# A change to a kernel

A Trainium2 kernel in Tile for eight cores. Each change is traced through the code before it is run; then its result is given, and at the end why.

## The inputs

From the reference program:

~~~python
D_MODEL = 1024
BATCH = 1
SEQ = 1024
DEPTH = 1
N_META = 16
BLK = 128
WINDOW = 128
ROPE_THETA = 10000.0
EPS = 1e-6
NEG_INF = -1e30
SWA_HQ = 8
SWA_HKV = 2
SWA_G = SWA_HQ // SWA_HKV
SWA_DH = 64
DIFF_H = 8
DIFF_DQ = 32
DIFF_DV = 2 * DIFF_DQ
IN_WIDTHS = (SWA_HQ * SWA_DH, SWA_HKV * SWA_DH, SWA_HKV * SWA_DH,
             DIFF_H * 2 * DIFF_DQ, DIFF_H * 2 * DIFF_DQ, DIFF_H * DIFF_DV)
IN_WIDTH = 2304
MIX_WIDTH = SWA_HQ * SWA_DH + DIFF_H * DIFF_DV
N_EXPERTS = 32
TOP_K = 4
D_FF = D_MODEL
SWIGLU_LIMIT = 7.0
SWIGLU_ALPHA = 1.702
MOE_BLK = 128
kernel_name = "hymba_swa_sink_diffattn_gptoss_moe"
_drawn_inputs = setup_float32
def setup_float32(seed: int = 0) -> dict:
    key = jax.random.key(0)
    ks = jax.random.split(key, 24)
    f32 = jnp.float32
    def nrm(k, shape, s):
        return jax.random.normal(k, shape, f32) * s
    def gain(k, shape):
        return 1.0 + 0.05 * jax.random.normal(k, shape, f32)
    return {
        "x": nrm(ks[0], (BATCH, SEQ, D_MODEL), 1.0),
        "meta_tokens": nrm(ks[1], (N_META, D_MODEL), 1.0),
        "g_attn": gain(ks[2], (DEPTH, D_MODEL)),
        "w_in": nrm(ks[3], (DEPTH, D_MODEL, IN_WIDTH), D_MODEL ** -0.5),
        "g_q_swa": gain(ks[4], (DEPTH, SWA_DH)),
        "g_k_swa": gain(ks[5], (DEPTH, SWA_DH)),
        "g_q_diff": gain(ks[6], (DEPTH, DIFF_DQ)),
        "g_k_diff": gain(ks[7], (DEPTH, DIFF_DQ)),
        "sink_swa": nrm(ks[8], (DEPTH, SWA_HQ), 0.5),
        "lambda_q1": nrm(ks[9], (DEPTH, DIFF_DQ), 0.1),
        "lambda_k1": nrm(ks[10], (DEPTH, DIFF_DQ), 0.1),
        "lambda_q2": nrm(ks[11], (DEPTH, DIFF_DQ), 0.1),
        "lambda_k2": nrm(ks[12], (DEPTH, DIFF_DQ), 0.1),
        "g_diff_head": gain(ks[13], (DEPTH, DIFF_DV)),
        "w_out": nrm(ks[14], (DEPTH, MIX_WIDTH, D_MODEL), MIX_WIDTH ** -0.5),
        "g_ffn": gain(ks[15], (DEPTH, D_MODEL)),
        "w_router": nrm(ks[16], (DEPTH, D_MODEL, N_EXPERTS), D_MODEL ** -0.5),
        "b_router": nrm(ks[17], (DEPTH, N_EXPERTS), 0.01),
        "w_mlp1": nrm(ks[18], (DEPTH, N_EXPERTS, D_MODEL, 2 * D_FF), D_MODEL ** -0.5),
        "b_mlp1": nrm(ks[19], (DEPTH, N_EXPERTS, 2 * D_FF), 0.02),
        "w_mlp2": nrm(ks[20], (DEPTH, N_EXPERTS, D_FF, D_MODEL), D_FF ** -0.5),
        "b_mlp2": nrm(ks[21], (DEPTH, N_EXPERTS, D_MODEL), 0.02),
    }
def setup_float32(seed=0):
    import zlib
    import numpy as np
    out = dict(_drawn_inputs(seed))
    spreads = {}
    factors = {'g_q_swa': 5.522,
     'g_k_swa': 3.717,
     'sink_swa': 8.0,
     'lambda_q2': 3.492,
     'b_mlp1': 5.73,
     'b_mlp2': 6.584}
    for name, (base, spread) in spreads.items():
        noise = np.random.default_rng([zlib.crc32(name.encode()), seed]).standard_normal(out[name].shape)
        drawn = base * np.exp(spread * noise) if base else spread * noise
        out[name] = __import__('jax').numpy.asarray(drawn.astype(out[name].dtype))
    for name, factor in factors.items():
        out[name] = (out[name] * factor).astype(out[name].dtype)
    return out
def setup_inputs():
    return {k: jnp.asarray(v).astype(jnp.bfloat16) for k, v in setup_float32(0).items()}
~~~

## The kernel

This version passes the check below. Parts that the changes do not touch are left out, as marked.

~~~python
import math
import numpy as np
import ml_dtypes
import concourse.bass as bass
from concourse import mybir
F32 = mybir.dt.float32
F16 = mybir.dt.float16
BF16 = mybir.dt.bfloat16
I32 = mybir.dt.int32
U32 = mybir.dt.uint32
OP = mybir.AluOpType
ACTF = mybir.ActivationFunctionType
AX = mybir.AxisListType.X
EPS = 1e-6
T = 1024
D = 1024
W = 256
GROUP = [list(range(8))]
def input_shard_spec():
    e8 = ("core_a", "core_b", "hbm")
    return {"sink_swa": (None, e8)}
def _rope_tables():
    pos = np.zeros(1088, np.float32)
    pos[:1024] = 16 + np.arange(1024)
    pos[1024:1040] = np.arange(16)
    pos[1056:1072] = np.arange(16)
    out = np.zeros((1088, 2, 48), np.float32)
    for off, d in ((0, 32), (16, 64)):
        inv = (10000.0 ** (-np.arange(0, d, 2, dtype=np.float32) / np.float32(d))).astype(np.float32)
        ang = pos[:, None] * inv[None, :]
        out[:, 0, off:off + d // 2] = np.cos(ang.astype(np.float64))
        out[:, 1, off:off + d // 2] = np.sin(ang.astype(np.float64))
    return out.reshape(1088, 96)
def _bc(ap, shape):
    return ap.broadcast_to(shape)
def kernel(tc, ins, outs):
    nc = tc.nc
    A = lambda k: ins[k][:]
    x = ins["x"][0]
    meta = ins["meta_tokens"][:, :]
    w_in = ins["w_in"][0]
    w_out = ins["w_out"][0]
    ident = np.eye(128, dtype=np.float32)
    ii, jj = np.meshgrid(np.arange(128), np.arange(128), indexing="ij")
    c_bf = np.concatenate(
        [ident, np.where(jj >= ii, 0.0, -1e30), np.where(jj <= ii, 0.0, -1e30),
         np.broadcast_to(np.arange(256.0), (128, 256))], axis=1
    ).astype(ml_dtypes.bfloat16)
    c_16 = np.concatenate(
        [ident, (ii < jj).astype(np.float32), np.broadcast_to(np.arange(128, dtype=np.float32), (128, 128)),
         np.ones((128, 128), np.float32), np.broadcast_to((4 * (np.arange(128) // 3) + 1 + np.arange(128) % 3)[:, None], (128, 128))],
        axis=1,
    ).astype(np.float16)
    own = np.zeros((8, 128, 72), np.float32)
    for c in range(8):
        own[c, :, c] = 1.0
        own[c, :, 8 + 4 * c] = 1.0
        own[c, :, 40 + 4 * c + 1] = 1.0
    ei = np.arange(32)
    keyc = np.concatenate([31.0 - ei, np.zeros(32)])
    reset = np.zeros((1, 32), np.float32)
    reset[0, :27] = np.where(np.arange(27) % 9 == 0, 0.0, 1.0)
    tokid = (np.arange(8)[None, None, :] * 128 + np.arange(128)[:, None, None] + np.zeros((1, 4, 1))).reshape(128, 32)
    c_32 = np.concatenate(
        [np.broadcast_to(reset.reshape(1, 32), (128, 32)), tokid,
         1024.0 + np.arange(128)[:, None], np.full((128, 64), -0.5), np.broadcast_to(np.arange(32.0), (128, 32)),
         1024.0 + np.arange(128)[:, None] + 128.0 * (np.arange(8)[None, :] % 2),
         np.broadcast_to(keyc, (128, 64)), np.eye(128, 32)],
        axis=1,
    ).astype(np.float32)
    d_rope = nc.inline_tensor(_rope_tables(), name="c_rope")
    d_bf = nc.inline_tensor(c_bf, name="c_bf")
    d_16 = nc.inline_tensor(c_16, name="c_16")
    d_32 = nc.inline_tensor(c_32, name="c_32")
    d_own = nc.inline_tensor(own.reshape(1024, 72), name="c_own")
    vall = nc.dram_tensor("vall", [T, D], F16)
    acc = nc.dram_tensor("acc", [T + 128, D], F16)
    acc2 = [nc.dram_tensor(f"acc2_{h}", [T + 256, 512], F16) for h in range(2)]
    gated = nc.dram_tensor("gated", [1, 64], F16)
    pid = nc.sync.partition_id()
    per = tc.alloc_tile_pool(name="per", bufs=1)
    wps = [tc.alloc_tile_pool(name="wp0", bufs=1, side="right")]
    def ptile(shape, dt, name):
        return per.tile(shape, dt, name=name)
    cbf = ptile([128, 640], BF16, "cbf")
    c16 = ptile([128, 640], F16, "c16")
    c32 = ptile([128, 32 + 32 + 1 + 64 + 32 + 8 + 64 + 32], F32, "c32")
    cown = ptile([128, 72], F32, "cown")
    idb, mprev, mnext, iota256 = cbf[:, 0:128], cbf[:, 128:256], cbf[:, 256:384], cbf[:, 384:640]
    id16, tri16, iota16, ones16 = c16[:, 0:128], c16[:, 128:256], c16[:, 256:384], c16[:, 384:512]
    didx16 = c16[:, 512:640]
    creset, ctok, cdump = c32[:, 0:32], c32[:, 32:64], c32[:, 64:65]
    cmh, ciota, cdump8 = c32[:, 65:129], c32[:, 129:161], c32[:, 161:169]
    ckey, cid32 = c32[:, 169:233], c32[:, 233:265]
    ctok16 = ptile([128, 32], F16, "ctok16")
    vecT = ptile([128, 8], F32, "vecT")
    x_own = ptile([128, D], BF16, "x_own")
    h_sb = ptile([128, D], F32, "h_sb")
    wr = ptile([128, 8, 32], BF16, "wr")
    br = ptile([1, 32], BF16, "br")
    gffn = ptile([128, D], BF16, "gffn")
    mixT = ptile([128, 8, 128], F16, "mixT")
    mixR = ptile([128, 8, 128], F16, "mixR")
    atp = tc.alloc_tile_pool(name="atp", bufs=1)
    ap1 = tc.alloc_tile_pool(name="ap1", bufs=1)
    ap2 = tc.alloc_tile_pool(name="ap2", bufs=2)
    psA = tc.alloc_tile_pool(name="psA", bufs=1, space=bass.MemoryType.PSUM)
    class Queue:
        last = None
        def dma_start(self, **kw):
            if self.last is None:
                r = nc.sync.dma_start(**kw)
            else:
                with tc.issue_after(self.last):
                    r = nc.sync.dma_start(**kw)
            self.last = r.ins
            return r
    sy = Queue()
    sy.dma_start(out=x_own[:], in_=x[bass.ds(pid * 128, 128), :])
    sy.dma_start(out=cbf[:], in_=d_bf[:, :])
    vrow = ap1.tile([8, 128], BF16, name="vrow")
    sy.dma_start(out=vrow[:], in_=A("g_attn").rearrange("o (t p) -> (o t) p", p=128))
    wcol = ap1.tile([128, 8, 2304], BF16, name="wcol")
    def load_cols(c0, n):
        sy.dma_start(out=wcol[:, :, c0:c0 + n], in_=w_in[:, c0:c0 + n].rearrange("(t p) f -> p t f", p=128))
    load_cols(0, 768)
    rope = ap1.tile([128, 2, 48], F32, name="rope")
    sy.dma_start(out=rope[:].rearrange("p a b -> p (a b)"), in_=d_rope[bass.ds(pid * 128, 128), :])
    ropem = ap1.tile([48, 2, 48], F32, name="ropem")
    sy.dma_start(out=ropem[:].rearrange("p a b -> p (a b)"), in_=d_rope[1024:1072, :])
    grow = ap1.tile([128, 192], BF16, name="grow")
    for dst, k, n in ((0, "g_q_diff", 32), (32, "g_q_swa", 64), (96, "g_k_diff", 32), (128, "g_k_swa", 64)):
        sy.dma_start(out=grow[:, dst:dst + n], in_=ins[k][0].partition_broadcast(128))
    xm = ap1.tile([48, D], BF16, name="xm")
    nc.gpsimd.memset(xm[:], 0.0)
    sy.dma_start(out=xm[0:16, :], in_=meta)
    sy.dma_start(out=xm[32:48, :], in_=meta)
    load_cols(768, 512)
    load_cols(1280, 512)
    sy.dma_start(out=c16[:], in_=d_16[:, :])
    load_cols(1792, 512)
    kv = pid // 4
    wm = ap1.tile([128, 8, 256], BF16, name="wm")
    for dst, off in ((0, pid * 64 + 1280), (64, kv * 64 + 512), (128, pid * 64 + 1792), (192, kv * 64 + 640)):
        sy.dma_start(out=wm[:, :, dst:dst + 64], in_=w_in[:, bass.ds(off, 64)].rearrange("(t p) f -> p t f", p=128))
    lamb = ap1.tile([128, 4, 32], BF16, name="lamb")
    for i, k in enumerate(("lambda_q1", "lambda_k1", "lambda_q2", "lambda_k2")):
        sy.dma_start(out=lamb[:, i, :], in_=ins[k][0].partition_broadcast(128))
    gdh = ap1.tile([128, 1], BF16, name="gdh")
    nc.gpsimd.memset(gdh[:], 1.0)
    sy.dma_start(out=gdh[64:128, :], in_=ins["g_diff_head"][0].unsqueeze(1))
    ghs = ap1.tile([128, 1], F32, name="ghs")
    nc.gpsimd.memset(ghs[:], 1.0)
    nc.gpsimd.memset(ghs[64:128, :], 1.0 - (0.8 - 0.6 * math.exp(-0.3 * 0)))
    sinkb = ap1.tile([128, 1], BF16, name="sinkb")
    sy.dma_start(out=sinkb[:], in_=ins["sink_swa"][0].partition_broadcast(128))
    sy.dma_start(out=c32[:], in_=d_32[:, :])
    sy.dma_start(out=cown[:], in_=d_own[bass.ds(pid * 128, 128), :])
    def load_bias(ev, tag="brow"):
        brow = wps[0].tile([24, 128], BF16, name=tag, bufs=2 if tag == "brow" else 1)
        sy.dma_start(out=brow[0:16, :], in_=ins["b_mlp1"][0, bass.ds(ev, 1), :].rearrange("e (t p) -> (e t) p", p=128))
        sy.dma_start(out=brow[16:24, :], in_=ins["b_mlp2"][0, bass.ds(ev, 1), :].rearrange("e (t p) -> (e t) p", p=128))
        return brow
    def gate(src, col):
        sy.dma_start(out=gated[0:1, col:col + 8], in_=src)
    prev = []
    def pace(paced):
        if paced and len(prev) > 1:
            gate(prev[-2], 24)
    def load_w1(b, ev, q, paced=True):
        w = wps[b].tile([128, 2, 8, 256], BF16, name=f"w1_{q}")
        pace(paced)
        for hf in range(2):
            c0 = hf * 1024 + q * 256
            sy.dma_start(out=w[:, hf], in_=ins["w_mlp1"][0, bass.ds(ev, 1), :, c0:c0 + 256].rearrange("e (t p) f -> p (e t) f", p=128))
        prev.append(w[0:1, 1, 0, 0:8].bitcast(F16))
        return w
    def load_w2(b, ev, q, paced=True):
        w = wps[b].tile([128, 8, 512], BF16, name=f"w2_{q}")
        pace(paced)
        sy.dma_start(out=w[:], in_=ins["w_mlp2"][0, bass.ds(ev, 1), :, q * 512:(q + 1) * 512].rearrange("e (t p) f -> p (e t) f", p=128))
        prev.append(w[0:1, 0, 0:8].bitcast(F16))
        return w
    def load_expert(b, ev, paced=True, tag="brow"):
        w1 = [load_w1(b, ev, q, paced) for q in range(4)]
        return load_bias(ev, tag), w1, [load_w2(b, ev, q, paced) for q in range(2)]
    wex = ([load_bias(pid * 4)], [load_w1(0, pid * 4, 0, False)], [])
    send = atp.tile([128, 8, 386], F16, name="send")
    recv = atp.tile([128, 8, 386], F16, name="recv")
    QT = atp.tile([128, 1024], F16, name="QT")
    KZ = atp.tile([128, 3, 1024], F16, name="KZ")
    KM = atp.tile([128, 48], F16, name="KM")
    KaM = atp.tile([128, 16], F16, name="KaM")
    vm = atp.tile([48, 129], F16, name="vm")
    zt = per.tile([128, D], F16, name="zt")
# ... lines 196 to 202 left out
    vps = psA.tile([128, 512], BF16, name="vps", tag="t")
    nc.tensor.transpose(vps[:, 0:8], vrow[:], idb[0:8, 0:8])
    nc.vector.tensor_copy(vecT[:], vps[:, 0:8])
    ssx = ap1.tile([128, 2], F32, name="ssx")
    def x_terms(xt, n, col, tag):
        junk = ap1.tile([128, D], F16, name="junk")
        nc.scalar.activation(junk[:n], xt[:n, :], ACTF.Square, accum_out=ssx[:n, col:col + 1])
        pt = psA.tile([128, 8, 128], BF16, name="pt", tag="t")
        for dt in range(8):
            nc.tensor.transpose(pt[:, dt, 0:n], xt[:n, dt * 128:(dt + 1) * 128], idb[:n, :n])
        full = ap1.tile([128, 8, n], F32, name=f"xf{tag}")
        nc.vector.tensor_tensor(full[:], pt[:, :, 0:n], _bc(vecT[:].unsqueeze(2), [128, 8, n]), OP.mult)
        hi = ap1.tile([128, 8, n], F16, name=f"xh{tag}")
        nc.scalar.copy(hi[:], full[:])
        lo = ap1.tile([128, 8, n], F16, name=f"xl{tag}")
        nc.vector.tensor_tensor(lo[:], full[:], hi[:], OP.subtract)
        sx2 = ap1.tile([128, 3], F32, name=f"sx{tag}")
# ... lines 220 to 225 left out
    def tables(rp, n, tag):
        tcs = ap1.tile([n, 2, 192], F32, name=f"tcs{tag}")
        for base in (0, 96):
            for off, fo, hf in ((0, 0, 16), (32, 16, 32)):
                b = base + off
                g = grow[:n, b:b + 2 * hf].rearrange("p (b d) -> p b d", d=hf)
                nc.gpsimd.tensor_tensor(tcs[:, 0, b:b + 2 * hf].rearrange("p (b d) -> p b d", d=hf), g,
# ... lines 233 to 235 left out
        t16 = ap1.tile([n, 2, 192], F16, name=f"t16{tag}")
# ... lines 237 to 240 left out
    def norm_rope(src, n, nh, hd, sxr, tcs, tb, outs_):
        eng = nc.gpsimd if n == 128 else nc.vector
        sq = ap2.tile([128, 512], F32, name="sq")[:].rearrange("p (h d) -> p h d", d=hd)
        nc.scalar.activation(sq[:n, :nh], src, ACTF.Square)
        ss = ap2.tile([128, 16], F32, name="ss")
        nc.vector.tensor_reduce(ss[:n, :nh], sq[:n, :nh], axis=AX, op=OP.add)
        nc.scalar.activation(ss[:n, :nh], ss[:n, :nh], ACTF.Sqrt, bias=sxr[:n, 0:1], scale=1.0 / hd)
        nc.vector.reciprocal(ss[:n, :nh], ss[:n, :nh])
        et = F16 if hd == 32 else F32
        tcs = tcs[1 if hd == 32 else 0]
        eng = nc.vector if hd == 32 else eng
        qn = ap2.tile([128, 512], et, name=f"qn{hd}")[:].rearrange("p (h d) -> p h d", d=hd)
        nc.vector.tensor_tensor(qn[:n, :nh], src, _bc(ss[:n, :nh].unsqueeze(2), [n, nh, hd]), OP.mult)
        hf = hd // 2
        t2 = ap2.tile([128, 512], et, name=f"t2{hd}")[:].rearrange("p (h d) -> p h d", d=hd)
# ... lines 256 to 258 left out
        t1 = ap2.tile([128, 512], et, name=f"t1{hd}")[:].rearrange("p (h d) -> p h d", d=hd)
        nc.vector.tensor_tensor(t1[:n, :nh], qn[:n, :nh], _bc(tcs[:, 0, tb:tb + hd].unsqueeze(1), [n, nh, hd]), OP.mult)
        outs_(t1, t2)
    def proj(c0, n, terms):
        pp = psA.tile([128, 512], F32, name="pp", tag="g", bufs=3)
        ops = [(t, dt) for t in terms for dt in range(8)]
        for i, (t, dt) in enumerate(ops):
            nc.tensor.matmul(pp[:, 0:n], t[:, dt, :], wcol[:, dt, c0:c0 + n], start=i == 0, stop=i == len(ops) - 1)
        return pp
# ... lines 268 to 271 left out
    def put_ka(t1, t2):
        b4 = lambda t: _bc(t[:, 0:2, :].unsqueeze(2), [128, 2, 4, 64])
        nc.vector.tensor_tensor(send[:, :, 192:256].rearrange("p (k r) d -> p k r d", r=4), b4(t1), b4(t2), OP.add)
# ... lines 275 to 287 left out
    nc.scalar.activation(send[:, :, 256:320], p_vd[:].rearrange("p (h d) -> p h d", d=64), ACTF.Copy, scale=sxx[:, 2:3])
    with tc.collective(replica_groups=GROUP, shared_outs=[recv[:]], sems=1) as cc:
        cc.remote_dma_broadcast_einops(recv[:], send[:], remote_sem=cc.sems[0], rearrange="R p S f -> S p R f")
        cc.wait_inc(cc.sems[0], 16, acquire=[recv[:]])
    mh, ml, sxm = x_terms(xm, 48, 1, "m")
    pm = psA.tile([48, 256], F32, name="pm", tag="m")
    for i, (t, dt) in enumerate([(t, dt) for t in (mh, ml) for dt in range(8)]):
        pm_last = nc.tensor.matmul(pm[:], t[:, dt, :], wm[:, dt, :], start=i == 0, stop=i == 15)
    kmt = ap1.tile([48, 128], F16, name="kmt")
# ... lines 297 to 304 left out
    kmp = psA.tile([128, 48], F16, name="kmp", tag="m")
# ... lines 306 to 309 left out
    warm = psA.tile([128, 512], F32, name="warm", tag="g", bufs=3)
# ... lines 311 to 313 left out
    gvec = atp.tile([128, 1], F32, name="gvec")
    lprod = ap1.tile([128, 2, 32], F32, name="lprod")
    lv = lamb[:].rearrange("p (a b) d -> p a b d", b=2)
    nc.vector.tensor_tensor(lprod[:], lv[:, :, 0, :], lv[:, :, 1, :], OP.mult)
    lsum = ap1.tile([128, 2], F32, name="lsum")
    nc.vector.tensor_reduce(lsum[:], lprod[:], axis=AX, op=OP.add)
    lexp = ap1.tile([128, 2], F32, name="lexp")
    with tc.issue_after(meta_last.ins):
        nc.scalar.activation(lexp[:], lsum[:], ACTF.Exp)
    nlam = atp.tile([128, 1], F32, name="nlam")
# ... lines 324 to 327 left out
    sinkf = atp.tile([128, 2], F32, name="sinkf")
    nc.vector.tensor_copy(sinkf[:, 0:1], sinkb[:])
    nc.vector.tensor_scalar(sinkf[:, 1:2], sinkb[:], -1.0, None, OP.mult)
    def gate(src, col):
        sy.dma_start(out=gated[0:1, col:col + 8], in_=src)
    gb = ap1.tile([128, 4], F32, name="gb")
# ... lines 334 to 336 left out
    qsc = atp.tile([128, 1], F32, name="qsc")
    unsafe = atp.tile([128, 1], I32, name="unsafe")
    nc.gpsimd.memset(qsc[:], 1.0)
    nc.vector.tensor_scalar(qsc[0:64, :], gb[0:64, 2:3], 10.0 * 32 ** -0.5, None, OP.is_le)
    nc.vector.tensor_scalar(unsafe[:], gb[:, 2:3], 10.0 * 32 ** -0.5, None, OP.is_gt)
    ap2.release()
    ap1.release()
    psA.release()
    wps.append(tc.alloc_tile_pool(name="wp1", bufs=1, side="right"))
    wop = tc.alloc_tile_pool(name="wop", bufs=1, side="right")
    wo = wop.tile([128, 8, D], BF16, name="wo")
# ... lines 348 to 354 left out
    for q in range(1, 4):
        wex[1].append(load_w1(0, pid * 4, q, False))
    for q in range(2):
        wex[2].append(load_w2(0, pid * 4, q, False))
    for j in range(9):
        sy.dma_start(out=acc[j * 128:(j + 1) * 128, :], in_=zt[:])
    ap1 = tc.alloc_tile_pool(name="ap1b", bufs=1)
    ap2 = tc.alloc_tile_pool(name="ap2b", bufs=2)
    psA = tc.alloc_tile_pool(name="psA2", bufs=1, space=bass.MemoryType.PSUM)
    nc.gpsimd.tensor_copy(ctok16[:], ctok)
    mixed = atp.tile([128, 8, 128], F16, name="mixed")
    negM = atp.tile([128, 8], F32, name="negM")
    rsum = ap1.tile([128, 8], F32, name="rsum")
    esink = ap1.tile([128, 8], F32, name="esink")
    for half in range(2):
        js = slice(half * 512, half * 512 + 512)
        tq = psA.tile([128, 4, 128], F16, name="tq", tag="o", bufs=2)
        tk = psA.tile([128, 4, 128], F16, name="tk", tag="st"[half])
# ... lines 373 to 380 left out
    def swa(j):
        s_ps = psA.tile([128, 512], F32, name="s_ps", tag="s")
# ... lines 383 to 386 left out
        for b in range(nb):
            m = mprev if lo + b < j else mnext if lo + b > j else None
            if m is not None:
                nc.tensor.matmul(s_ps[:, b * 128:(b + 1) * 128], idb, m, start=True, stop=False)
# ... lines 391 to 393 left out
        mx = ap2.tile([128, 1], F32, name="mx")
        nc.vector.tensor_reduce(mx[:], s_ps[:, 0:nk + 16], axis=AX, op=OP.max)
        nc.vector.tensor_scalar(negM[:, j:j + 1], mx[:], -0.125, sinkf[:, 1:2], OP.mult, OP.min)
        P = ap2.tile([128, 401], F16, name="P")
# ... lines 398 to 400 left out
        t_ps = psA.tile([128, 4, 128], F16, name="t_ps", tag="t")
# ... lines 402 to 404 left out
        PTs = ap2.tile([128, 4, 128], F16, name="PTs")
        nc.vector.tensor_copy(PTs[:, 0:nb, :], t_ps[:, 0:nb, :])
        nc.vector.tensor_copy(PTs[0:16, 3, :], t_ps[0:16, 3, :])
        o_ps = psA.tile([128, 64], F32, name="o_ps", tag="t")
# ... lines 409 to 411 left out
        den = ap2.tile([128, 1], F32, name="den")
# ... lines 413 to 415 left out
    for c in range(2):
        qs = slice(c * 512, (c + 1) * 512)
        PT = ap2.tile([128, 8, 2, 512], F16, name="PT")
        ov = [psA.tile([128, 4, 65], F32, name="o2", tag="o", bufs=2) for part in range(2)]
        def pv(kt):
            for part in range(2):
                for qt in range(4):
                    nc.tensor.matmul(ov[part][:, qt, :], PT[:, kt, part, qt * 128:(qt + 1) * 128], recv[:, kt, 256:321],
                                     start=False, stop=kt == 7, skip_group_check=True)
        stm = psA.tile([128, 2, 512], F32, name="stm", tag="big", bufs=2)
        nc.tensor.matmul(stm[0:48, 0, :], KM[:], QT[:, qs], start=True, stop=True)
        PTm = ap2.tile([48, 512], F16, name="PTm")
        nc.scalar.activation(PTm[:], stm[0:48, 0, :], ACTF.Exp, scale=32 ** -0.5)
        for kt in range(8):
            st = psA.tile([128, 2, 512], F32, name="st", tag="big", bufs=2)
# ... lines 431 to 433 left out
            if kt == 0:
                for part in range(2):
                    for qt in range(4):
                        nc.tensor.matmul(ov[part][:, qt, :], PTm[part * 32:part * 32 + 16, qt * 128:(qt + 1) * 128],
                                         vm[part * 32:part * 32 + 16, 0:65], start=qt == 0, stop=False,
                                         skip_group_check=True)
            else:
                pv(kt - 1)
            if kt % 2 == 0:
                swa(c * 4 + kt // 2)
        pv(7)
        if c == 1:
            wst = psA.tile([128, 2, 512], F32, name="wst", tag="big", bufs=2)
            for _ in range(9):
                nc.tensor.matmul(wst[:, 0, :], id16, PT[:, 7, 1, :], start=True, stop=True)
        rc = ap2.tile([128, 2, 4], F32, name="rc")
# ... lines 450 to 452 left out
        od = ap2.tile([128, 2, 4, 64], F32, name="od")
# ... lines 454 to 457 left out
        vs = ap2.tile([128, 4], F32, name="vs")
# ... lines 459 to 463 left out
    with tc.If(redo > 0):
        for j in range(8):
            ob = ap2.tile([128, 2, 64], F32, name="ob")
            fqp = psA.tile([128, 128], F16, name="fqp", tag="t")
            nc.tensor.transpose(fqp[:], recv[:, j, 0:128], id16)
            q = ap2.tile([128, 128], F16, name="fq")
            nc.vector.tensor_copy(q[:], fqp[:])
            for part in range(2):
                fs = psA.tile([128, 2, 512], F32, name="fs", tag="big", bufs=2)
                fm = psA.tile([128, 16], F32, name="fm", tag="s")
# ... lines 474 to 476 left out
                mx3 = ap2.tile([128, 4], F32, name="mx3")
# ... lines 478 to 481 left out
                fP = ap2.tile([128, 1040], F16, name="fP")
# ... lines 483 to 488 left out
                fT = psA.tile([128, 8, 128], F16, name="fT", tag="t")
                fTm = psA.tile([16, 128], F16, name="fTm", tag="s")
# ... lines 491 to 493 left out
                fS = ap2.tile([128, 8, 128], F16, name="fS")
                fSm = ap2.tile([16, 128], F16, name="fSm")
                nc.vector.tensor_copy(fS[:], fT[:])
                nc.vector.tensor_copy(fSm[:], fTm[:])
                fo = psA.tile([128, 64], F32, name="fo", tag="o", bufs=2)
# ... lines 499 to 505 left out
            vr = ap2.tile([128, 1], F32, name="vr")
# ... lines 507 to 511 left out
    for c in range(2):
        mt = psA.tile([128, 4, 128], F16, name="mt", tag="st"[c])
        for qt in range(4):
            nc.tensor.transpose(mt[:, qt, :], mixed[:, c * 4 + qt, :], id16)
        nc.vector.tensor_scalar(mixT[:, c * 4:c * 4 + 4, :], mt[:], gvec[:], None, OP.mult)
    with tc.collective(replica_groups=GROUP, shared_outs=[mixR[:]], sems=1) as cc:
        cc.remote_dma_broadcast_einops(mixR[:], mixT[:], remote_sem=cc.sems[0], rearrange="R p S f -> S p R f")
        cc.wait_inc(cc.sems[0], 16, acquire=[mixR[:]])
    psA.release()
    ap2.release()
    ap1.release()
    atp.release()
    bp1 = tc.alloc_tile_pool(name="bp1", bufs=1)
    psM = tc.alloc_tile_pool(name="psM", bufs=1, space=bass.MemoryType.PSUM)
    mps = [psM.tile([128, 512], F32, name=f"mp{i}") for i in range(4)]
    yps = [psM.tile([128, 512], F32, name=f"yp{i}") for i in range(2)]
    for i in range(4):
        nc.tensor.matmul((mps[2], yps[0], yps[1], mps[3])[i][:], id16, c16[:, 0:512], start=True, stop=True)
    junk2 = bp1.tile([128, 512], F16, name="junk2")
    ssh = bp1.tile([128, 4], F32, name="ssh")
    v16 = bp1.tile([128, D], F16, name="v16")
# ... lines 533 to 541 left out
    vtp = psM.tile([128, 8, 128], F16, name="vtp", tag="bp", bufs=2)
    vT = bp1.tile([128, 8, 128], F16, name="vT")
# ... lines 544 to 553 left out
    Gall = bp1.tile([128, 8, 32], F32, name="Gall")
    rcv = [bp1.tile([128, 8, 512], F16, name=f"rcv{h}") for h in range(2)]
# ... lines 556 to 558 left out
    with tc.collective(replica_groups=GROUP, shared_outs=[rcv[0][:], rcv[1][:], Gall[:]], sems=3) as cc:
        def send_v(h):
            cc.remote_dma_broadcast_einops(rcv[h][:], v16[:, h * 512:(h + 1) * 512], remote_sem=cc.sems[h], repeat="R p f -> S p R f")
        send_v(0)
        lg = bp1.tile([128, 32], F32, name="lg")
        nc.vector.tensor_copy(lg[:], lgp)
        top = bp1.tile([128, 8], F32, name="top")
        tix = bp1.tile([128, 8], U32, name="tix")
        nc.vector.max_with_indices(top[:], tix[:], lg[:])
        ntop = bp1.tile([128, 1], F32, name="ntop")
        nc.vector.tensor_scalar(ntop[:], top[:, 0:1], -1.0, None, OP.mult)
        ex = bp1.tile([128, 32], F32, name="ex")
        nc.scalar.activation(ex[:], lg[:], ACTF.Exp, bias=ntop[:])
        tixf = bp1.tile([128, 4], F32, name="tixf")
        nc.vector.tensor_copy(tixf[:], tix[:, 0:4])
        sel = bp1.tile([128, 4, 32], F32, name="sel")
        nc.vector.tensor_tensor(sel[:], _bc(ciota.unsqueeze(1), [128, 4, 32]), _bc(tixf[:].unsqueeze(2), [128, 4, 32]), OP.is_equal)
        selm = bp1.tile([128, 32], F32, name="selm")
        nc.vector.tensor_reduce(selm[:], sel[:].rearrange("p k e -> p e k"), axis=AX, op=OP.add)
        gs = bp1.tile([128, 1], F32, name="gs")
        nc.vector.scalar_tensor_tensor(ex[:], ex[:], 1.0, selm[:], OP.mult, OP.mult, accum_out=gs[:])
        nc.vector.reciprocal(gs[:], gs[:])
        gate_t = bp1.tile([128, 32], F32, name="gate_t")
        nc.vector.tensor_scalar(gate_t[:], ex[:], gs[:], None, OP.mult)
        cc.remote_dma_broadcast_einops(Gall[:], gate_t[:], remote_sem=cc.sems[2], repeat="R p e -> S p R e")
        send_v(1)
        cc.wait_inc(cc.sems[2], 16, acquire=[Gall[:]])
        for h in range(2):
            cc.wait_inc(cc.sems[h], 16, acquire=[rcv[h][:]])
    gate(Gall[0:1, 0, 0:4].bitcast(F16), 16)
    for h in range(2):
# ... lines 590 to 592 left out
    mall = bp1.tile([128, 8, 32], F16, name="mall")
# ... lines 594 to 598 left out
    key = bp1.tile([128, 24], F32, name="key")
    cntd = bp1.tile([128, 24], F32, name="cntd")
    load = bp1.tile([128, 8], F32, name="load")
    v3 = lambda t: t.rearrange("p (c f) -> p c f", f=3)
    nc.vector.scalar_tensor_tensor(v3(key[:]), cnt4[:, :, 1:4], 32.0, v3(ckey[:, 0:24]), OP.mult, OP.add)
    colv = bp1.tile([24, 4], F32, name="colv")
    j24 = bp1.tile([24, 24], F32, name="j24")
    nc.vector.scalar_tensor_tensor(j24[:], key[0:24], 1.0, cid32[0:24, 0:24], OP.mult, OP.mult, accum_out=colv[:, 0:1])
    nc.vector.scalar_tensor_tensor(j24[:], key[0:24], colv[:, 0:1], ones16[0:24, 0:24], OP.is_gt, OP.mult, accum_out=colv[:, 2:3])
    perm = bp1.tile([24, 24], F16, name="perm")
# ... lines 609 to 612 left out
    ck = bp1.tile([128, 8], F32, name="ck")
    ckm = bp1.tile([128, 1], F32, name="ckm")
    cm = bp1.tile([128, 8, 8], F32, name="cm")
    cr = bp1.tile([128, 8], F32, name="cr")
    myr = bp1.tile([128, 1], F32, name="myr")
    oh8 = bp1.tile([128, 8], F32, name="oh8")
    eidf = bp1.tile([128, 4], F32, name="eidf")
    eidi = bp1.tile([128, 4], I32, name="eidi")
    srt = bp1.tile([128, 2, 24], F32, name="srt")
    io8 = ciota[:, 0:8]
    def my_rank(src, r):
        nc.vector.scalar_tensor_tensor(ck[:], load[:], 8.0, io8, OP.mult, OP.add)
        nc.vector.scalar_tensor_tensor(oh8[:], ck[:], 1.0, cown[:, 0:8], OP.mult, OP.mult, accum_out=ckm[:])
        nc.vector.scalar_tensor_tensor(oh8[:], ck[:], ckm[:], ones16[:, 0:8], OP.is_lt, OP.mult, accum_out=myr[:])
        nc.vector.scalar_tensor_tensor(oh8[:], io8, myr[:], src, OP.is_equal, OP.mult, accum_out=eidf[:, r + 1:r + 2])
        nc.vector.tensor_copy(eidi[:, r + 1:r + 2], eidf[:, r + 1:r + 2])
    my_rank(ids[:, 0:8], 0)
    ccol = bp1.tile([24, 128], F16, name="ccol")
    Gsel = bp1.tile([128, 4, 8], F32, name="Gsel")
    cnti = bp1.tile([128, 4, 4], I32, name="cnti")
    pos = bp1.tile([128, 4, 8], F32, name="pos")
    tabr = bp1.tile([128, 4, 8, 3], F16, name="tabr")
    nc.gpsimd.memset(tabr[:], 1.0)
    nc.gpsimd.tensor_copy(tabr[:, :, :, 0], ctok16[:].rearrange("p (k r) -> p k r", r=8))
    ovf = bp1.tile([128, 4], F32, name="ovf")
    ovp = bp1.tile([128, 4, 4], I32, name="ovp")
    def select(k, onehot):
        gm = bp1.tile([128, 8, 32], F32, name="gm")
        nc.vector.tensor_tensor(gm[:], Gall[:], _bc(onehot.unsqueeze(1), [128, 8, 32]), OP.mult)
        nc.vector.tensor_reduce(Gsel[:, k, :], gm[:], axis=AX, op=OP.add)
    def slots(k0, K):
# ... lines 644 to 646 left out
        m9 = bp1.tile([128, K, 9], F16, name=f"m9_{k0}")
        nc.gpsimd.memset(m9[:], 0.0)
        m16 = m9[:, :, 1:9]
        nc.vector.tensor_scalar(m16, Gsel[:, k0:k0 + K, :], 0.0, None, OP.is_gt)
        cp1, cp0 = yps[0][:, col:col + K * 9], yps[0][:, col + K * 9:col + K * 9 + n]
        nc.tensor.matmul(cp1, ones16, m9[:].rearrange("p e r -> p (e r)"), start=True, stop=True)
        nc.tensor.matmul(cp0, tri16, m16, start=True, stop=True)
        big = bp1.tile([128, n], F32, name=f"big{k0}")
        nc.vector.tensor_scalar(big[:].rearrange("p (e r) -> p e r", r=8), m16, -4096.0, 4096.0, OP.mult, OP.add)
        incl9 = bp1.tile([128, K * 9], F32, name=f"incl{k0}")
        nc.vector.tensor_tensor_scan(incl9[:], creset[:, 0:K * 9], cp1, 0.0, OP.mult, OP.add)
        nc.vector.tensor_tensor(big[:], big[:], cp0, OP.add)
        i9 = incl9[:].rearrange("p (e r) -> p e r", r=9)
        nc.vector.tensor_tensor(pos[:, k0:k0 + K, :], i9[:, :, 0:8], big[:].rearrange("p (e r) -> p e r", r=8), OP.add)
        nc.gpsimd.tensor_copy(tabr[:, k0:k0 + K, :, 1], Gsel[:, k0:k0 + K, :])
        ntot = i9[:, :, 8]
        nc.vector.tensor_scalar(cnti[:, k0:k0 + K, 0], ntot, 1.0, float(W), OP.max, OP.min)
        nc.vector.tensor_copy(ovf[:, k0:k0 + K], ntot)
    def passes():
        for p in range(1, 4):
            cl = bp1.tile([128, 4], F32, name=f"cl{p}")
            nc.vector.tensor_scalar(cl[:], ovf[:], float(-W * p), 1.0, OP.add, OP.max)
            nc.vector.tensor_scalar(cnti[:, :, p], cl[:], float(W), None, OP.min)
            nc.vector.tensor_scalar(ovp[:, :, p], ovf[:], float(W * p), None, OP.is_gt)
    select(0, cown[:, 8:40])
    slots(0, 1)
    wop.release()
    bp2 = tc.alloc_tile_pool(name="bp2", bufs=2)
    turn = [0, 0]
    def width(k, p):
        nv = nc.tensor.value_load(cnti[0:1, k:k + 1, p:p + 1].rearrange("p a b -> p (a b)"), min_val=1, max_val=W)
        rg = nc.tensor.shape_register(k)
        nc.tensor.move_shape([rg], [[(1, nv)]])
        return rg
    def head(k, p):
        O = bp2.tile([128, 8, W], BF16, name="O", bufs=2)
        ps = pos[:, k, :]
        if p:
            psh = bp2.tile([128, 8], F32, name="psh")
            nc.vector.tensor_scalar(psh[:], ps, float(-W * p), None, OP.add)
            ps = psh[:]
        for r in range(8):
            nc.vector.tensor_scalar(O[:, r, :], iota256, ps[:, r:r + 1], None, OP.is_equal)
        rg = width(k, p) if k == 0 and p == 0 else None
        XT = None
        if k == 0 and p == 0:
            XT = bp2.tile([128, 8, W], BF16, name="XT")
            for d2 in range(4):
                mp = mps[d2]
                for q in range(2):
                    dt = 2 * d2 + q
                    for r in range(8):
                        nc.tensor.matmul(mp[:, q * W:(q + 1) * W].shape_from_register(rg),
                                         rcv[dt // 4][:, r, (dt % 4) * 128:(dt % 4 + 1) * 128], O[:, r, :].shape_from_register(rg),
                                         start=r == 0, stop=r == 7)
                dst = XT[:, 2 * d2:2 * d2 + 2, :].rearrange("p a w -> p (a w)")
                nc.scalar.copy(dst, mp[:])
        tabp = psM.tile([128, 2, 3], F32, name="tabp", tag="bp", bufs=2)
        for s in range(2):
            for r in range(8):
                nc.tensor.matmul(tabp[:, s, :], O[:, r, s * 128:(s + 1) * 128], tabr[:, k, r, :], start=r == 0, stop=r == 7)
        tab = bp2.tile([128, 2, 3], F32, name="tab", bufs=4)
        nc.vector.tensor_copy(tab[:], tabp[:])
        sx = bp2.tile([128, 2], F32, name="sx")
        nc.vector.tensor_scalar(sx[:], tab[:, :, 2], -1.0, 1.0, OP.mult, OP.add)
        nc.vector.tensor_tensor(sx[:], sx[:], cdump8[:, 0:2] if k == 3 and p == 0 else _bc(cdump, [128, 2]), OP.mult)
        sidx = bp2.tile([128, 2], U32, name="sidx", bufs=4)
        nc.vector.tensor_tensor(sidx[:], sx[:], tab[:, :, 0], OP.add)
        xgs = []
        if k or p:
            gidx = bp2.tile([128, 2], U32, name="gidx")
            nc.vector.tensor_copy(gidx[:], tab[:, :, 0])
            for s in range(2):
                xg = bp2.tile([128, D], F16, name="xg", bufs=6)
                nc.gpsimd.indirect_dma_start(xg[:], None, vall[:, :], bass.IndirectOffsetOnAxis(gidx[:, s:s + 1], 0))
                xgs.append(xg)
        return (k if k or p else rg), p, XT, tab, sidx, xgs
    def tail(pre):
        k, p, XT, tab, sidx, xgs = pre
        rg = width(k, p)
        XT = bp2.tile([128, 8, W], BF16, name="XT", bufs=2)
        for s in range(2):
            xp = psM.tile([128, 8, 128], F16, name="xp", tag="bp", bufs=2)
            for dt in range(8):
                nc.tensor.transpose(xp[:, dt, :], xgs[s][:, dt * 128:(dt + 1) * 128], id16)
            nc.vector.tensor_copy(XT[:, :, s * 128:(s + 1) * 128], xp[:])
        return rg, p, XT, tab, sidx, xgs
    cur = head(0, 0)
    nc.scalar.activation(ssh[:, 0:1], gate_t[:, 0:1], ACTF.Sigmoid)
    ys_last = [None]
    tp_last = [None]
    evs = [pid * 4]
    prev.clear()
    late, heads = {}, []
    def later_rounds():
        nc.vector.tensor_copy(srt[:, 1, :], ids)
        nc.vector.tensor_copy(v3(cntd[:]), cnt4[:, :, 1:4])
        nc.vector.scalar_tensor_tensor(j24[:], cntd[0:24], 1.0, cid32[0:24, 0:24], OP.mult, OP.mult, accum_out=colv[:, 1:2])
        nc.vector.tensor_scalar(ccol[:], ones16[0:24, :], colv[:, 1:2], None, OP.mult)
        nc.tensor.matmul(scn, ccol[:], perm[:], start=True, stop=True)
        nc.vector.tensor_copy(srt[:, 0, :], scn)
        for r in range(2):
            rs = slice(8 * r, 8 * r + 8)
            nc.vector.tensor_tensor(cm[:], _bc(ck[:].unsqueeze(2), [128, 8, 8]), _bc(ck[:].unsqueeze(1), [128, 8, 8]), OP.is_gt)
            nc.vector.tensor_reduce(cr[:], cm[:], axis=AX, op=OP.add)
            nc.vector.tensor_tensor(cm[:], _bc(cr[:].unsqueeze(2), [128, 8, 8]), _bc(io8.unsqueeze(1), [128, 8, 8]), OP.is_equal)
            nc.vector.tensor_tensor(cm[:], cm[:], _bc(srt[:, 0, rs].unsqueeze(1), [128, 8, 8]), OP.mult)
            nc.vector.tensor_reduce(cr[:], cm[:], axis=AX, op=OP.add)
            nc.vector.tensor_tensor(load[:], load[:], cr[:], OP.add)
            my_rank(srt[:, 1, 8 * r + 8:8 * r + 16], r + 1)
    def pick(k):
        nc.vector.tensor_scalar(oh[:], ciota, eidf[:, k:k + 1], None, OP.is_equal)
        select(k, oh[:])
    oh = bp1.tile([128, 32], F32, name="oh")
    pick(1)
    slots(1, 1)
    heads.append(head(1, 0))
    def size_tables():
        for k in range(2, 4):
            pick(k)
        slots(2, 2)
        passes()
        late["ovi"] = ovi = bp1.tile([128, 1], I32, name="ovi")
        ovm = bp1.tile([128, 1], F32, name="ovm")
        nc.vector.tensor_reduce(ovm[:], ovf[:], axis=AX, op=OP.max)
        nc.vector.tensor_scalar(ovi[:], ovm[:], float(W), None, OP.is_gt)
        heads.extend(head(i, 0) for i in range(2, 4))
    def expert(k, p, brow, w1, w2, pre, nxt=None):
        last = k == 3 or p > 0
        vp = psM.tile([128, 24], BF16, name="vp", tag="bp", bufs=2)
        nc.tensor.transpose(vp[:], brow[:], idb[0:24, 0:24])
        vec = bp2.tile([128, 24], F32, name="vec")
        nc.vector.tensor_copy(vec[:], vp[:])
        nc.vector.tensor_scalar(vec[:, 8:16], vec[:, 8:16], 1.0, None, OP.add)
        rg, _, XT, tab, sidx, _ = pre
        H = bp2.tile([128, 8, W], BF16, name="H")
        gl = bp2.tile([128, 8, W], F16, name="gl", bufs=1)
        sg = bp2.tile([128, 8, W], F16, name="sg", bufs=1)
        ln = bp2.tile([128, 8, W], F16, name="ln", bufs=1)
        for ft in range(8):
            mp = mps[turn[0] % 4]
            turn[0] += 1
            for half in range(2):
                for dt in range(8):
                    nc.tensor.matmul(mp[:, half * W:(half + 1) * W].shape_from_register(rg),
                                     w1[ft // 2][:, half, dt, (ft % 2) * 128:(ft % 2 + 1) * 128], XT[:, dt, :].shape_from_register(rg),
                                     start=dt == 0, stop=dt == 7)
            nc.vector.tensor_scalar(gl[:, ft, :], mp[:, 0:W], vec[:, ft:ft + 1], 7.0, OP.add, OP.min)
            nc.scalar.activation(ln[:, ft, :], mp[:, W:2 * W], ACTF.Identity, bias=vec[:, ft + 8:ft + 9])
            step = 2 if ft >= 6 else 3
            if ft in (2, 5, 7):
                sl = slice(ft - step + 1, ft + 1)
                nc.scalar.activation(sg[:, sl], gl[:, sl], ACTF.Sigmoid, scale=1.702)
                nc.vector.tensor_scalar(ln[:, sl], ln[:, sl], 8.0, -6.0, OP.min, OP.max)
                nc.vector.tensor_tensor(gl[:, sl], gl[:, sl], ln[:, sl], OP.mult)
                nc.vector.tensor_tensor(H[:, sl], gl[:, sl], sg[:, sl], OP.mult)
        if k == 0 and nxt:
            later_rounds()
        if k == 1 and nxt:
            size_tables()
        after = nxt() if nxt and k > 1 else None
        YT = bp2.tile([128, 8, W], F16, name="YT", bufs=1)
        def mlp2(dt):
            yp = yps[turn[1] % 2]
            turn[1] += 1
            for ft in range(8):
                nc.tensor.matmul(yp[:, 0:W].shape_from_register(rg), w2[dt // 4][:, ft, (dt % 4) * 128:(dt % 4 + 1) * 128],
                                 H[:, ft, :].shape_from_register(rg), start=ft == 0, stop=ft == 7)
            nc.scalar.activation(YT[:, dt, :], yp[:, 0:W], ACTF.Identity, bias=vec[:, 16 + dt:17 + dt])
        def back(s, d0, d1, dst, disjoint):
            bpp = psM.tile([128, d1 - d0, 128], F16, name="bpp", tag="bp", bufs=2)
            for dt in range(d0, d1):
                tp_last[0] = nc.tensor.transpose(bpp[:, dt - d0, :], YT[:, dt, s * 128:(s + 1) * 128], id16)
            ys = bp2.tile([128, (d1 - d0) * 128], F16, name="ys")
            ys_last[0] = nc.vector.tensor_scalar(ys[:], bpp[:].rearrange("p a b -> p (a b)"), tab[:, s, 1:2], None, OP.mult)
            return nc.gpsimd.indirect_dma_start(dst, bass.IndirectOffsetOnAxis(sidx[:, s:s + 1], 0), ys[:], None,
                                                **({} if disjoint else dict(compute_op=OP.add)))
        if not last:
            for dt in range(8):
                mlp2(dt)
            for s in range(2):
                back(s, 0, 8, acc[:, :], False)
        else:
            for h in range(2):
                for dt in range(h * 4, h * 4 + 4):
                    mlp2(dt)
                sc = [back(s, h * 4, h * 4 + 4, acc2[h][:, :], p == 0) for s in range(2)]
                if p == 0:
                    tc.declare_no_dep(sc[1].ins, sc[0].ins, reason="the two tiles hold different tokens and dump rows")
        if nxt and k < 2:
            after = nxt()
        return after
    def overflow(over):
        with tc.If(over > 0):
            for k, last_pass in ((0, 3), (1, 3), (2, 1)):
                for p in range(1, last_pass + 1):
                    more = nc.values_load(ovp[0:1, k:k + 1, p:p + 1].rearrange("p a b -> p (a b)"), min_val=0, max_val=1)
                    with tc.If(more > 0):
                        sy.last = None
                        expert(k, p, *load_expert(1, evs[k], False), tail(head(k, p)))
        sy.last = None
    weights = [(wex[0][0], wex[1], wex[2])]
    for k in range(4):
        if k >= 1:
            evs.append(nc.sync.value_load(eidi[0:1, k:k + 1], min_val=0, max_val=31))
            weights.append(load_expert(k % 2, evs[k]))
        if k == 3:
            over = nc.values_load(late["ovi"][0:1, 0:1], min_val=0, max_val=1)
            rx = [wps[0].tile([128, 8, 512], F16, name=f"rx{h}", tag=f"w1_{h}") for h in range(2)]
            with tc.collective(replica_groups=GROUP, shared_outs=[rx[0][:], rx[1][:]], sems=2) as cc:
                for h in range(2):
                    cc.remote_dma_broadcast_einops(rx[h][:], acc[0:T, h * 512:(h + 1) * 512], remote_sem=cc.sems[h],
                                                   rearrange="R (S p) f -> S p R f")
                expert(3, 0, *weights[3], cur)
                for h in range(2):
                    cc.wait_inc(cc.sems[h], 16, acquire=[rx[h][:]])
        else:
            cur = expert(k, 0, *weights[k], cur, lambda: tail(heads[k]))
    overflow(over)
    fin = [bp1.tile([128, 512], BF16, name=f"fin{h}") for h in range(2)]
    bp2.release()
    fp = tc.alloc_tile_pool(name="fp", bufs=1)
    every = [fp.tile([128, 8, 512], BF16, name=f"every{h}") for h in range(2)]
    with tc.collective(replica_groups=GROUP, shared_outs=[t[:] for t in rcv + every], sems=4) as cc:
        for h in range(2):
            cc.remote_dma_broadcast_einops(rcv[h][:], acc2[h][0:T, :], remote_sem=cc.sems[h], rearrange="R (S p) f -> S p R f")
        for h in range(2):
            for r in range(8):
                nc.tensor.matmul(mps[h][:], id16, rx[h][:, r, :], start=r == 0, stop=False)
        for h in range(2):
            cc.wait_inc(cc.sems[h], 16, acquire=[rcv[h][:]])
            for r in range(8):
                nc.tensor.matmul(mps[h][:], id16, rcv[h][:, r, :], start=False, stop=r == 7)
            nc.vector.tensor_tensor(fin[h][:], mps[h][:], h_sb[:, h * 512:(h + 1) * 512], OP.add)
            cc.remote_dma_broadcast_einops(every[h][:], fin[h][:], remote_sem=cc.sems[2 + h], repeat="R p f -> S p R f")
        for h in range(2):
            cc.wait_inc(cc.sems[2 + h], 16, acquire=[every[h][:]])
    for h in range(2):
        sy.dma_start(out=outs[0][0].rearrange("(r p) f -> p r f", p=128)[:, :, h * 512:(h + 1) * 512], in_=every[h][:])
    fp.release()
    bp1.release()
    psM.release()
    per.release()
    wps[1].release()
    wps[0].release()
~~~

## The check

Each version is built for the chip and then run in the instruction-level simulator with its race detector on. The run must end, and the outputs must be finite and agree with the reference within bounds. A version can fail by a data race, a semaphore race, a deadlock, NaN or inf, wrong values, a read of memory that it has not written, or a refusal by the build. The simulator fills memory that was never written with NaN and refuses most reads of bytes that still belong to an earlier tile. Tile gives a tile its slot at its first write; tiles of one tag take their slots in the order in which the code first writes them, while other ready work may be reordered; a deadlock over slots is found when the kernel is built. The race detector takes semaphore waits and drains, with what follows from them, as order. Queue order serves between TensorE's matmuls and transposes, except in the row-tile case below; on another engine it does not order a compute instruction's write after an earlier compute instruction's read, whatever the distance. It also counts as data races, when nothing orders them, two engines on one PSUM bank and 32-partition quadrant, reads included; two matmuls from different row tiles of one tiling mode into one bank and quadrant; and two Pool instructions in which different Q7 cores both read or both write the same 16 partitions, the cores being counted from each operand's start partition. A wait on an engine's compute instruction covers its earlier compute instructions. Most reads of SBUF or PSUM bytes last written under another tensor's name are refused, padding included.

## Change 1, to the kernel above

~~~diff
--- before.py
+++ after.py
@@ -3,6 +3,7 @@
 import ml_dtypes
 import concourse.bass as bass
 from concourse import mybir
+from concourse.libnrt import PhysicalAddress, get_dma_mask_from_physical, logical_to_physical_core_id
 F32 = mybir.dt.float32
 F16 = mybir.dt.float16
 BF16 = mybir.dt.bfloat16
@@ -817,7 +818,7 @@
             bpp = psM.tile([128, d1 - d0, 128], F16, name="bpp", tag="bp", bufs=2)
             for dt in range(d0, d1):
                 tp_last[0] = nc.tensor.transpose(bpp[:, dt - d0, :], YT[:, dt, s * 128:(s + 1) * 128], id16)
-            ys = bp2.tile([128, (d1 - d0) * 128], F16, name="ys")
+            ys = bp2.tile([128, (d1 - d0) * 128], F16, name="ys" if d1 - d0 == 8 else "ysl", bufs=2 if d1 - d0 == 8 else 4)
             ys_last[0] = nc.vector.tensor_scalar(ys[:], bpp[:].rearrange("p a b -> p (a b)"), tab[:, s, 1:2], None, OP.mult)
             return nc.gpsimd.indirect_dma_start(dst, bass.IndirectOffsetOnAxis(sidx[:, s:s + 1], 0), ys[:], None,
                                                 **({} if disjoint else dict(compute_op=OP.add)))
@@ -878,9 +879,17 @@
             for r in range(8):
                 nc.tensor.matmul(mps[h][:], id16, rcv[h][:, r, :], start=False, stop=r == 7)
             nc.vector.tensor_tensor(fin[h][:], mps[h][:], h_sb[:, h * 512:(h + 1) * 512], OP.add)
-            cc.remote_dma_broadcast_einops(every[h][:], fin[h][:], remote_sem=cc.sems[2 + h], repeat="R p f -> S p R f")
         for h in range(2):
-            cc.wait_inc(cc.sems[2 + h], 16, acquire=[every[h][:]])
+            for arm in tc.SwitchCoreId([mybir.EngineType.Pool], n=128):
+                base = arm.logical - arm.logical % 8
+                phys = [logical_to_physical_core_id(base + r, arm.node_id_4) for r in range(8)]
+                to = PhysicalAddress.from_phys(phys[0], node_id=arm.node_id_4)
+                masks = [get_dma_mask_from_physical(c, phys[0]) for c in phys]
+                r = arm.logical % 8
+                cc.remote_dma(every[h][:, r, :], fin[h][:], remote_sem=cc.sems[2 + h], pid=to.pnc, routing_id=to.rid,
+                              dma_engine_mask=masks[r])
+                if r == 0:
+                    cc.wait_inc(cc.sems[2 + h], sum(bin(m).count("1") for m in masks), acquire=[every[h][:]])
     for h in range(2):
         sy.dma_start(out=outs[0][0].rearrange("(r p) f -> p r f", p=128)[:, :, h * 512:(h + 1) * 512], in_=every[h][:])
     fp.release()
~~~

### Trace

1. The diff, in order.
 - Import: three helper names from `concourse.libnrt`; no memory touched.
 - `back`: the tile `ys` keeps tag "ys", bufs 2, when `d1 - d0 == 8`; half-width tiles move to tag "ysl" with 4 slots of 512 F16 columns (1024 bytes).
 - Final collective: the broadcast of `fin[h]` to every core, and the wait for 16 on `cc.sems[2 + h]`, are removed. In their place is a per-core switch on Pool, a `cc.remote_dma` into `every[h][:, r, :]` of one core, and a wait only in arms with `r == 0`. Touched: `every`, `fin`, `cc.sems[2]`, `cc.sems[3]`.

2. `ys` tiles. For k = 0, 1, 2 at p = 0, `back(s, 0, 8, ...)` runs twice and uses "ys", 2048 bytes, two slots. For k = 3 and for overflow passes there are four calls, (h, s) = (0,0), (0,1), (1,0), (1,1), each 1024 bytes, so all four get distinct "ysl" slots. In an overflow pass p = 1 the first reuse of slot 0 comes after four scatters; Tile makes the new VectorE write wait for the release by the old scatter. Each tile is written whole by `ys_last[0] = nc.vector.tensor_scalar(ys[:], ...)` before its DMA reads it. No reader precedes a writer here.

3. Does the added 4 x 1024 bytes fit? Per partition, padded to 32 bytes:
 - `wp0`: four w1 of 8192, two w2 of 8192, brow 2 x 256: 49664.
 - `wp1`: 49152.
 - `per`: 18944.
 - `bp1`: `rcv` 16384, `v16` and `vT` 4096, `junk2`, `Gall` and `gm` 3072, `fin` 2048, small tables about 4448: 30048 in printed tiles.
 - `bp2`: O 8192, XT 8192, xg 12288, H 8192, gl/sg/ln 12288, YT 4096, ys 4096, ysl 4096, small tiles 640: 62080.

 The sum is 209888, against about 208 KiB = 212992 usable according to the Trainium skill's SBUF page. Some 3,000 bytes remain for any `bp1` tiles in lines left out. Those lines cannot be counted, so a refusal for space is possible but not shown. `wop` is released before `bp2` is allocated, so it does not add to this sum.

4. Source operand of the new send. `fin[h]` is BF16 [128, 512], written by `nc.vector.tensor_tensor(fin[h][:], mps[h][:], h_sb[...], OP.add)`. The destination slice `every[h][:, r, :]` is also [128, 512] BF16 with 128 partitions on dim 0. Shapes and dtypes agree, and both are SBUF, which a DMA may touch. The matmul input loops are unchanged: `rx` and `rcv` supply r = 0..7, with start at the first of `rx` and stop at the last of `rcv`.

5. Run the arms for a group of eight with base = 0.
 - logical 0: r = 0; target `phys[0]`, itself; writes row 0 of its own `every[h]`; then waits.
 - logical 3: r = 3; target `phys[0]`; writes `every[h][:, 3, :]` on core 0; no wait.
 - logical 7: r = 7; target `phys[0]`; writes row 7 on core 0; no wait.

 For both h, core 0 thus receives rows 0..7 of both halves. `to` is built from `phys[0]` in every arm; no arm names another destination.

6. Does core 0's wait count match? Sender r uses `masks[r]`, and core 0 waits for `sum(bin(m).count("1") for m in masks)`, the total of the engines named. If each participating engine adds one, the wait equals the whole sum over eight senders, and no partial arrival can meet it. The old constant 16 would be eight senders with two engines each; the helper's mask sizes are not printed, but the sum follows them. `cc.sems[2]` and `cc.sems[3]` are separate for h = 0 and 1. Nothing on core 0 shows a semaphore fault.

7. What did the removed lines supply on cores 1 to 7? The old `cc.remote_dma_broadcast_einops(every[h][:], fin[h][:], ..., repeat="R p f -> S p R f")` filled all eight rows of `every[h]` on every core, and the old wait with `acquire=[every[h][:]]` ran on every core. After the change, what writes `every[h]` on core 3? The tile appears in four places: its allocation, the `shared_outs` list, the new sends, and the final output DMA. The sends reach core 0 only. The `shared_outs` list names the tile but carries no data. Nothing writes it on core 3.

8. Is the reader limited to core 0 as well? The lines after the collective are unchanged: `sy.dma_start(out=outs[0][0].rearrange(...)[:, :, h * 512:(h + 1) * 512], in_=every[h][:])`. They lie outside the `for arm` block and outside `if r == 0`, so all eight cores execute both DMAs. On core 3 the first, h = 0, reads 128 x 8 x 512 BF16 values that no instruction produced under the name `every0`.

9. What do those bytes hold on core 3? `bp2.release()` comes just before `fp = tc.alloc_tile_pool(name="fp", bufs=1)`. `fp` is on the same side, so it takes over the start of the released region. `every` needs 2 x 8192 = 16384 bytes of the former 62080. The early tiles there, such as O at 4096 bytes per slot and XT at 4096, were written during `head` and `tail`. The bytes therefore carry earlier tiles' data, with NaN in any gap never written. A read of them is exactly what the check refuses.

10. Could it be harmless if only core 0's output is compared? The comparison would then see correct rows, but the refusal concerns the read itself, and it occurs on seven cores whatever is compared. It could pass only if those cores' reads were not checked or the collective's declaration counted as a write; no printed line gives that.

11. Ranking. The space total is tight, with hidden lines deciding, and it is not established. The send, the switch and core 0's count show no fault. The unguarded output DMA on cores 1 to 7 is certain on every schedule, since no writer exists there at all. The forecast is a refused read of another tile's bytes in `every[0]`, with finite stale values or NaN as what would follow if the read were let through.

Verdict before the run: it reads memory that it has not written, or goes out of bounds (chance of passing: 22 in 100).

### Result

The version read memory that it had not written, or went out of bounds.

~~~text
concourse.bass_interp.WorkerFailure: Worker process crashed during simulation: 2 (exit code 1), 3 (exit code 1), 4 (exit code 1), 5 (exit code 1), 6 (exit code 1), 7 (exit code 1), 8 (exit code 1)
Worker 2 raised RuntimeError: Attempt to read data for sbuf tensor every0_6386 (id: 564) accessed memory that's potentially conflicting with
- O_2762 (line 683, id: 327)
~~~

## Trying a fix

Steps 7 to 9 found it. Worker 2, likely core 1, reads `every0_6386` (id 564); line 683 and id 327 belong to `O_2762`, the earlier tile. Workers 2 to 8 fit the seven receiverless cores. Only the `r == 0` core may run the output DMAs.

~~~diff
--- before.py
+++ after.py
@@ -891,6 +891,8 @@
                 if r == 0:
                     cc.wait_inc(cc.sems[2 + h], sum(bin(m).count("1") for m in masks), acquire=[every[h][:]])
-    for h in range(2):
-        sy.dma_start(out=outs[0][0].rearrange("(r p) f -> p r f", p=128)[:, :, h * 512:(h + 1) * 512], in_=every[h][:])
+    for arm in tc.SwitchCoreId([mybir.EngineType.Pool], n=128):
+        if arm.logical % 8 == 0:
+            for h in range(2):
+                nc.gpsimd.dma_start(out=outs[0][0].rearrange("(r p) f -> p r f", p=128)[:, :, h * 512:(h + 1) * 512], in_=every[h][:])
     fp.release()
     bp1.release()
~~~

Cores 1 to 7 then never read `every`, while the receiving core still waits for both counts after the join and writes both halves. The switch form and its engine are those already built in the collective, and no SBUF is added. The risks are a plain Pool DMA inside an arm, and a comparison that wants the output from all eight cores, which a gather to one core cannot give. A receiver that stores alone is the evident aim. Chance of passing: 72 in 100.

The patched version passed the check.

The patch cures the fault: seven cores no longer read `every`, and the gather to one core stays. The run, not made on a chip, confirms that stores from the receiving core alone satisfy the check. "Only the `r == 0` core may run the output DMAs" is too strong: any core given all rows may. The output moves to Pool's queue, and seven cores store nothing. A guard beside `cc.wait_inc` was not tried.

## Why change 1 failed

The deciding rule, no read of another tile's bytes, is the check's and the message's. Before the change, the `repeat="R p f -> S p R f"` push filled all rows on every core, and the declared count held the output DMAs until they had landed. By the code, a chip would store stale bytes from seven cores; this was not run on a chip, and whether anything uses those stores is not printed.

The trace in hindsight. Steps 7 and 8 decided it: no writer of `every` on cores 1 to 7, and an unguarded reader on all eight.

Step 5, "then waits", is false: `cc.wait_inc` executes nothing here and makes later accesses of `every[h]` wait. Step 7, the old wait "ran on every core", is false for the same reason. Step 7, "appears in four places", is false: `acquire=[every[h][:]]` makes five, though it writes nothing.

Step 3's sum recounts to 209888 with about 3,000 left; its doubt rested on left-out lines, and the result settles it, since the build ended and the simulation began. Step 6's one increment per engine named was an assumption about unprinted helpers; the patched version passed with that sum unchanged. Step 10's question of what is compared is answered in part: the patched version passed although seven cores run no output DMA.

To carry over. When a broadcast to all cores becomes sends to one core, check every later read of the destination on the cores that no longer receive: an announced count, padded at the join, brings them no data.
